# Rescheduling of the token-sum pipeline in the seven-product FFN steps, with a reordered norm step after the differential layer

A Trainium2 kernel in raw Bass, reviewed for correctness before it was run.

## The reference

~~~python
import math
import jax, jax.numpy as jnp
from jax import lax
import numpy as np
D_MODEL = 1024
BATCH = 1
SEQ = 256
DEPTH = 4
HEAD_DIM = 128
N_HEADS = D_MODEL // HEAD_DIM
N_DIFF_HEADS = D_MODEL // (2 * HEAD_DIM)
D_FF = 2816
ROPE_THETA = 500000.0
ROT_DIM = HEAD_DIM // 4
Q_BLOCK = 128
N_MIXERS = 3
EPS = 1e-6
NEG = -1e30
SB_NEG = -1e4
N_SB = (DEPTH + 2) // 3
N_DIFF = (DEPTH + 1) // 3
N_FOX = DEPTH // 3
kernel_name = "hybrid_sb_diff_fox_macaron"
F32 = jnp.float32
def rms_norm(x, g):
    xf = x.astype(F32)
    y = xf * lax.rsqrt(jnp.mean(xf * xf, axis=-1, keepdims=True) + EPS)
    return (y * g.astype(F32)).astype(x.dtype)
def swiglu(x, w_gate, w_up, w_down):
    return (jax.nn.silu(x @ w_gate) * (x @ w_up)) @ w_down
def partial_rope(x, pos):
    half = ROT_DIM // 2
    inv = ROPE_THETA ** (-jnp.arange(half, dtype=F32) * 2.0 / ROT_DIM)
    ang = pos.astype(F32)[:, None] * inv[None, :]
    cos = jnp.cos(ang)[None, :, None, :]
    sin = jnp.sin(ang)[None, :, None, :]
    xr = x[..., :ROT_DIM].astype(F32)
    x1, x2 = xr[..., :half], xr[..., half:]
    rot = jnp.concatenate([x1 * cos - x2 * sin, x2 * cos + x1 * sin], axis=-1).astype(x.dtype)
    return jnp.concatenate([rot, x[..., ROT_DIM:]], axis=-1)
def to_heads(t, n_heads):
    B, S, W = t.shape
    return t.reshape(B, S, n_heads, W // n_heads).transpose(0, 2, 1, 3)
def from_heads(t):
    B, H, S, d = t.shape
    return t.transpose(0, 2, 1, 3).reshape(B, S, H * d)
def block_mask(i, n_keys, strict):
    qpos = i * Q_BLOCK + jnp.arange(Q_BLOCK)
    kpos = jnp.arange(n_keys)
    if strict:
        return kpos[None, :] < qpos[:, None]
    return kpos[None, :] <= qpos[:, None]
def rev_excl_cumsum(a, n_kb):
    a4 = a.reshape(*a.shape[:-1], n_kb, Q_BLOCK)
    ar = jnp.arange(Q_BLOCK)
    upper = (ar[None, :] > ar[:, None]).astype(F32)
    within = jnp.einsum('...nc,dc->...nd', a4, upper)
    br = jnp.arange(n_kb)
    upper_b = (br[None, :] > br[:, None]).astype(F32)
    later_blocks = jnp.einsum('...n,mn->...m', jnp.sum(a4, axis=-1), upper_b)
    return (within + later_blocks[..., None]).reshape(a.shape)
def stick_breaking_attention(q, k, v):
    S = q.shape[2]
    scale = HEAD_DIM ** -0.5
    outs = []
    for i in range(S // Q_BLOCK):
        n_keys = (i + 1) * Q_BLOCK
        qb = q[:, :, i * Q_BLOCK:n_keys]
        z = jnp.einsum('bhqd,bhkd->bhqk', qb, k[:, :, :n_keys], preferred_element_type=F32) * scale
        z = jnp.where(block_mask(i, n_keys, strict=True), z, SB_NEG)
        log_one_minus = jax.nn.log_sigmoid(-z)
        w = jnp.exp(z + log_one_minus + rev_excl_cumsum(log_one_minus, i + 1))
        outs.append(jnp.einsum('bhqk,bhkd->bhqd', w.astype(v.dtype), v[:, :, :n_keys]))
    return jnp.concatenate(outs, axis=2)
def differential_attention(q, k, v, lam):
    B, H2, S, _ = q.shape
    Hd = H2 // 2
    scale = HEAD_DIM ** -0.5
    outs = []
    for i in range(S // Q_BLOCK):
        n_keys = (i + 1) * Q_BLOCK
        qb = q[:, :, i * Q_BLOCK:n_keys]
        s = jnp.einsum('bhqd,bhkd->bhqk', qb, k[:, :, :n_keys], preferred_element_type=F32) * scale
        s = jnp.where(block_mask(i, n_keys, strict=False), s, NEG)
        p = jax.nn.softmax(s, axis=-1).reshape(B, Hd, 2, Q_BLOCK, n_keys)
        a = p[:, :, 0] - lam * p[:, :, 1]
        outs.append(jnp.einsum('bhqk,bhkd->bhqd', a.astype(v.dtype), v[:, :, :n_keys]))
    return jnp.concatenate(outs, axis=2)
def forgetting_attention(q, k, v, log_f):
    S = q.shape[2]
    scale = HEAD_DIM ** -0.5
    c = jnp.cumsum(log_f.astype(F32), axis=-1)
    outs = []
    for i in range(S // Q_BLOCK):
        n_keys = (i + 1) * Q_BLOCK
        qb = q[:, :, i * Q_BLOCK:n_keys]
        s = jnp.einsum('bhqd,bhkd->bhqk', qb, k[:, :, :n_keys], preferred_element_type=F32) * scale
        s = s + c[:, :, i * Q_BLOCK:n_keys, None] - c[:, :, None, :n_keys]
        s = jnp.where(block_mask(i, n_keys, strict=False), s, NEG)
        p = jax.nn.softmax(s, axis=-1)
        outs.append(jnp.einsum('bhqk,bhkd->bhqd', p.astype(v.dtype), v[:, :, :n_keys]))
    return jnp.concatenate(outs, axis=2)
def setup_inputs(seed: int = 0) -> dict:
    key = jax.random.key(seed)
    ks = jax.random.split(key, 13)
    D, F = D_MODEL, D_FF
    x = jax.random.normal(ks[0], (BATCH, SEQ, D), F32)
    norm_g = 1.0 + 0.02 * jax.random.normal(ks[1], (DEPTH, 3, D), F32)
    final_g = 1.0 + 0.02 * jax.random.normal(ks[2], (D,), F32)
    ffn_w_gate = jax.random.normal(ks[3], (DEPTH, 2, D, F), F32) * D ** -0.5
    ffn_w_up = jax.random.normal(ks[4], (DEPTH, 2, D, F), F32) * D ** -0.5
    ffn_w_down = jax.random.normal(ks[5], (DEPTH, 2, F, D), F32) * F ** -0.5
    w_qkv = jax.random.normal(ks[6], (DEPTH, D, 3 * D), F32) * D ** -0.5
    w_o = jax.random.normal(ks[7], (DEPTH, D, D), F32) * D ** -0.5
    diff_lambda = 0.1 * jax.random.normal(ks[8], (N_DIFF, 4, HEAD_DIM), F32)
    diff_subln_g = 1.0 + 0.02 * jax.random.normal(ks[9], (N_DIFF, 2 * HEAD_DIM), F32)
    fox_w_f = jax.random.normal(ks[10], (N_FOX, D, N_HEADS), F32) * 0.5 * D ** -0.5
    fox_b_f = 2.0 + 0.1 * jax.random.normal(ks[11], (N_FOX, N_HEADS), F32)
    return {"x": x, "norm_g": norm_g, "final_g": final_g,
            "ffn_w_gate": ffn_w_gate, "ffn_w_up": ffn_w_up, "ffn_w_down": ffn_w_down,
            "w_qkv": w_qkv, "w_o": w_o,
            "diff_lambda": diff_lambda, "diff_subln_g": diff_subln_g,
            "fox_w_f": fox_w_f, "fox_b_f": fox_b_f}
def reference(x, norm_g, final_g, ffn_w_gate, ffn_w_up, ffn_w_down, w_qkv, w_o,
              diff_lambda, diff_subln_g, fox_w_f, fox_b_f):
    S = x.shape[1]
    pos = jnp.arange(S)
    for i in range(DEPTH):
        kind = i % N_MIXERS
        j = i // N_MIXERS
        x = x + 0.5 * swiglu(rms_norm(x, norm_g[i, 0]), ffn_w_gate[i, 0], ffn_w_up[i, 0], ffn_w_down[i, 0])
        h = rms_norm(x, norm_g[i, 1])
        q, k, v = jnp.split(h @ w_qkv[i], 3, axis=-1)
        if kind == 0:
            mix = from_heads(stick_breaking_attention(
                to_heads(q, N_HEADS), to_heads(k, N_HEADS), to_heads(v, N_HEADS)))
        elif kind == 1:
            B_, S_, _ = q.shape
            qh = partial_rope(q.reshape(B_, S_, 2 * N_DIFF_HEADS, HEAD_DIM), pos).transpose(0, 2, 1, 3)
            kh = partial_rope(k.reshape(B_, S_, 2 * N_DIFF_HEADS, HEAD_DIM), pos).transpose(0, 2, 1, 3)
            vh = to_heads(v, N_DIFF_HEADS)
            lam_init = 0.8 - 0.6 * math.exp(-0.3 * i)
            lp = diff_lambda[j].astype(F32)
            lam = jnp.exp(jnp.sum(lp[0] * lp[1])) - jnp.exp(jnp.sum(lp[2] * lp[3])) + lam_init
            o = differential_attention(qh, kh, vh, lam)
            o = rms_norm(o, diff_subln_g[j]) * (1.0 - lam_init)
            mix = from_heads(o)
        else:
            log_f = jax.nn.log_sigmoid((h @ fox_w_f[j] + fox_b_f[j]).astype(F32))
            mix = from_heads(forgetting_attention(
                to_heads(q, N_HEADS), to_heads(k, N_HEADS), to_heads(v, N_HEADS),
                log_f.transpose(0, 2, 1)))
        x = x + mix @ w_o[i]
        x = x + 0.5 * swiglu(rms_norm(x, norm_g[i, 2]), ffn_w_gate[i, 1], ffn_w_up[i, 1], ffn_w_down[i, 1])
    return rms_norm(x, final_g)
_drawn_inputs = setup_inputs
def setup_inputs(seed=0):
    import zlib
    import numpy as np
    out = dict(_drawn_inputs(seed))
    spreads = {}
    factors = {'final_g': 7.805, 'diff_subln_g': 14.876, 'fox_b_f': 31.064, 'fox_w_f': 8.0}
    for name, (base, spread) in spreads.items():
        noise = np.random.default_rng([zlib.crc32(name.encode()), seed]).standard_normal(out[name].shape)
        drawn = base * np.exp(spread * noise) if base else spread * noise
        out[name] = __import__('jax').numpy.asarray(drawn.astype(out[name].dtype))
    for name, factor in factors.items():
        out[name] = (out[name] * factor).astype(out[name].dtype)
    return out
~~~

## The kernel before

This version passed the check below.

Parts that the change does not touch are left out, as marked.

~~~python
import math
from contextlib import ExitStack
import numpy as np
import concourse.bass as bass
from concourse import mybir
F32 = mybir.dt.float32
F32R = mybir.dt.float32r
ALU = mybir.AluOpType
ACT = mybir.ActivationFunctionType
AX_X = mybir.AxisListType.X
P = 128
D, T, FF, DEPTH = 1024, 256, 2816, 4
HD = 128
DT = D // P
TB = T // P
COLS = 256
CHUNK = DT * COLS
HALF = CHUNK // 2
UNITS = FF // COLS
SEVEN = 2, 5, 8
PLAIN = [s for s in range(UNITS) if s not in SEVEN and s - 1 not in SEVEN]
PAIRS = D // COLS
FFN_CHUNKS = 3 * UNITS + 3 * len(SEVEN)
ATT_CHUNKS = 4 * PAIRS
CHUNKS = DEPTH * (2 * FFN_CHUNKS + ATT_CHUNKS)
NORMS = 3 * DEPTH + 1
V_BANK = 2, 3, 2, 0
APART = 1, 2, 0, 3
BANKS = 4
HALF_D = D // 2
FIRST_KS = DT // 2
EARLY_LOADS = 20
CONSTS = 6
IDLE_TURNS = 20
IDLE_BETWEEN = 8
RAW = 4
DMA_SCRATCH = 8192
RING = 6
SCALE = HD ** -0.5
EPS = 1e-6
NEG = -1e30
TRI = T + P
ROWS = slice(0, P), slice(P, TRI)
STICK, DIFF, FOX = range(3)
KINDS = [i % 3 for i in range(DEPTH)]
LAM_INIT = 0.8 - 0.6 * math.exp(-0.3 * KINDS.index(DIFF))
ROT = 32
C_ONES, C_IDENT, C_LATER, C_CUM = 0, 128, 256, 384
C_STRICT_T, C_CAUSAL, C_COS, C_SIN = 640, 1024, 1408, 1664
C_END = 1920
HALVES_SWAPPED = [(i + ROT // 2) % ROT for i in range(ROT)]
ATT_ORDER = ([("v", 0), ("v", 1), ("q", 0), ("k", 0), ("v", 2), ("v", 3), ("q", 1), ("k", 1)]
             + [x for j in range(2, PAIRS) for x in (("q", j), ("k", j), ("o", j - 2))]
             + [("o", PAIRS - 2), ("o", PAIRS - 1)])
FORMS = "t1", "t3", "t2", "t4"
PARTS = "b11", "t1", "t2", "b21", "t3", "t4", "b22"
PAIR_ORDER = *PARTS[:5], "down", *PARTS[5:]
def ffn_order():
    order = []
    for s in range(UNITS):
        if s in SEVEN:
            order += [(what, s - (what == "down")) for what in PAIR_ORDER]
        elif s - 1 in SEVEN:
            continue
        elif s - 2 in SEVEN:
            order += [("top", s), ("bottom", s), ("down", s - 2), ("down", s - 1)]
        else:
            order += [("top", s), ("bottom", s)] + [("down", s - 1)] * (s > 0)
    return order + [("down", UNITS - 1)]
FFN_ORDER = ffn_order()
# ... lines 71 to 99 left out
SUMS, EXTRA = RAW, RAW + 1
def plan():
    uses, loads, users, places = [], [], [], {}
    for layer, n, c0, att, no in phases():
        order = ATT_ORDER if att else FFN_ORDER
        for w, (what, j) in enumerate(order, c0):
            p = no * len(SEVEN) + SEVEN.index(j) if what in PARTS else None
            if what in ("t1", "t4"):
                uses.append((what, no, j, SUMS, None))
# ... lines 109 to 122 left out
            if what == "t1":
                earlier = SEVEN.index(j) - 1
                loads.append(("b22", layer, n % 3, j, EXTRA,
                              ("top", no * len(PLAIN) + 1) if earlier < 0 else
                              ("lo", c0 + order.index(("b22", SEVEN[earlier])) + 1)))
    return uses, loads
USES, LOADS = plan()
def trunk(nc, stream, x_in, gains, consts, lam_in, subln_in, wf_in, bf_in, final_in, out):
    with ExitStack() as ctx:
        def sb(name, shape, dt=F32):
            return ctx.enter_context(nc.sbuf_tensor(name, shape, dt))
        def sem(name):
            return ctx.enter_context(nc.semaphore(name))
        with ExitStack() as attention_ctx:
            v = attention_ctx.enter_context(nc.sbuf_tensor("v", [P, TB, D], F32))
            q_t = attention_ctx.enter_context(nc.sbuf_tensor("q_t", [P, 2, T], F32))
            k_t = attention_ctx.enter_context(nc.sbuf_tensor("k_t", [P, 2, T], F32))
            w_t = attention_ctx.enter_context(nc.sbuf_tensor("w_t", [P, 2, TRI], F32))
            r_diag = attention_ctx.enter_context(nc.sbuf_tensor("r_diag", [P, T], F32))
# ... lines 142 to 149 left out
        with ExitStack() as form_ctx:
            scratch_r = form_ctx.enter_context(nc.sbuf_tensor("scratch_r", [P, 4, 2 * TRI], F32R))
            wide_r = form_ctx.enter_context(nc.sbuf_tensor("wide_r", [P, DT * TRI], F32R))
# ... lines 153 to 157 left out
        with ExitStack() as cst_ctx:
            cst_r = cst_ctx.enter_context(nc.sbuf_tensor("cst_r", [P, C_END], F32R))
# ... lines 160 to 185 left out
        acc = ctx.enter_context(nc.psum_tensor("acc", [P, 4, 512], F32))
        work = ctx.enter_context(nc.psum_tensor("work", [P, 4, 512], F32))
# ... lines 188 to 202 left out
        b22_loaded, form_ready = sem("b22_loaded"), sem("form_ready")
        token_sums_ready, token_hi_ready, token_lo_ready = (
            sem("token_sums_ready"), sem("token_hi_ready"), sem("token_lo_ready"))
        part_psum, part_copied, pair_sums_ready = sem("part_psum"), sem("part_copied"), sem("pair_sums_ready")
        pair_silu_ready, pair_h_ready = sem("pair_silu_ready"), sem("pair_h_ready")
# ... lines 208 to 261 left out
        cum_dram = nc.dram_tensor("cum_rows", (8, T), F32, kind="Internal").ap()
# ... lines 263 to 267 left out
        def token_sum(i):
            return wide_flat[:, i * HALF_D:(i + 1) * HALF_D]
        S1, S2, S3, S4 = 1, 0, 4, 2
        def token_hi(i):
            if i in (S1, S2):
                at = 0 if i == S1 else 2
                return scratch_r[:, at:at + 2, 2 * T:2 * TRI]
            at = 5 if i == S3 else 3
            return wide_r[:, at * HALF_D:(at + 1) * HALF_D]
        def token_part(i, k):
            at = 0 if i == S1 else 2 if i == S2 else 5 if i == S3 else 3
            if i in (S1, S2):
                hi = scratch_r[:, at + k // 2, 2 * T + k % 2 * P:2 * T + (k % 2 + 1) * P]
            else:
# ... lines 282 to 299 left out
        def hidden_bank(s):
            return work[:, 0 if s == 0 else 3 if s - 1 in SEVEN else 2, :]
        def hidden_source(s):
            return h_first if s == 0 else h_sb
        def wide_chunk(w, c):
            return w[:, c % RING, :].rearrange("p (k n) -> p k n", k=FIRST_KS)
        def slot_free(eng, c):
# ... lines 307 to 319 left out
            elif what in PARTS:
                eng.wait_ge(part_psum, (no * len(SEVEN) + SEVEN.index(j)) * len(PARTS) + PARTS.index(what) + 1)
            elif what == "v":
                eng.wait_ge(v_psum, layer * PAIRS + j // 2 * 2 + 2)
# ... lines 324 to 329 left out
        def _(sp):
# ... lines 331 to 348 left out
            for i in range(EARLY_LOADS, len(LOADS)):
                load(i)
            for i, bank in enumerate(banks_of(NORMS - 1)):
                cols = slice(bank // TB * HALF_D, (bank // TB + 1) * HALF_D)
                if i == BANKS - 1:
# ... lines 354 to 360 left out
        def _(pool):
# ... lines 362 to 364 left out
            for n in range(NORMS - 1):
                pool.wait_ge(mean_ready, n + 1)
                nc.gpsimd.tensor_tensor(r_col[:, 0:1], mean[:, 0:1], half_neg[:, 0:1], ALU.pow)
                nc.gpsimd.tensor_tensor(r_col[:, 1:2], mean[:, 1:2], half_neg[:, 1:2], ALU.pow).then_inc(r_col_ready, 1)
                if n == 3 * KINDS.index(DIFF) + 1:
                    pool.wait_ge(ovar_ready, PAIRS)
                    nc.gpsimd.tensor_tensor(r_apart[:, 0:1], mean_apart[:, 0:1], half_neg[:, 0:1], ALU.pow)
# ... lines 372 to 378 left out
        def _(act):
# ... lines 380 to 383 left out
                act.wait_ge(act_step, own[0])
            def hi(c):
                what, no, j, place, count = USES[c]
                if what in FORMS:
                    act.wait_ge(form_ready, (no * len(SEVEN) + SEVEN.index(j)) * len(FORMS) + FORMS.index(what) + 1)
                else:
                    act.wait_ge(b22_loaded if place == EXTRA else raw_loaded[place], 16 * count)
                slot_free(act, c)
                nc.scalar.activation(w_hi[:, c % RING, :], raw_at(place), ACT.Copy).then_inc(hi_ready, 1)
            def first_hi(half):
                if half == 0:
                    act.wait_ge(raw_half_loaded, 16)
                    nc.scalar.activation(w_hi[:, 0, 0:HALF], raw[:, 0, 0:HALF], ACT.Copy).then_inc(hi_half_ready, 1)
                else:
                    act.wait_ge(raw_loaded[0], 16)
                    nc.scalar.activation(w_hi[:, 0, HALF:], raw[:, 0, HALF:], ACT.Copy).then_inc(hi_ready, 1)
                    split[0] = 1
            def split_to(c):
                while split[0] <= min(c, CHUNKS - 1):
                    hi(split[0])
                    split[0] += 1
            def ffn(layer, n, c0, _, f):
                split_to(c0 + (4 if n else 3))
                def hidden_hi(s):
                    u = f * UNITS + s
                    act.wait_ge(h_psum, u + 1)
                    nc.scalar.activation(m_hi[:, u % 2 * 2:u % 2 * 2 + 2, :], halves(hidden_bank(s)),
                                         ACT.Copy).then_inc(h_hi_ready, 1)
                def token_sums_hi():
                    for i, which in enumerate((S3, S1, S2, S4)):
                        act.wait_ge(token_sums_ready, BANKS * f + i + 1)
                        source = halves(token_sum(which)) if which in (S1, S2) else token_sum(which)
                        nc.scalar.activation(token_hi(which), source, ACT.Copy).then_inc(token_hi_ready, 1)
                def silu(s, tb):
                    act.wait_ge(gu_psum, (f * len(PLAIN) + PLAIN.index(s)) * TB + tb + 1)
                    nc.scalar.activation(hidden_source(s)[tb], unit_bank(s, tb)[:, 0:COLS], ACT.Silu,
                                         scale=r_col[:, tb:tb + 1]).then_inc(silu_ready, 1)
                def plain_step(s):
                    if s == 0:
                        act.wait_ge(r_col_ready, n + 1)
                        silu(0, 0)
                        silu(0, 1)
                        split_to(c0 + 5)
                        token_sums_hi()
                        return
                    if s == 1:
                        hidden_hi(0)
                    else:
                        split_to(c0 + FFN_ORDER.index(("down", s - 1)) + 1)
                        hidden_hi(s - 2)
                        hidden_hi(s - 1)
                    if s == UNITS - 1:
                        silu(s, 0)
                        silu(s, 1)
                        split_to(c0 + FFN_CHUNKS + 1)
                        hidden_hi(s)
                        return
                    q = c0 + FFN_ORDER.index(("b11", s + 1))
                    split_to(q + 1)
                    silu(s, 0)
                    silu(s, 1)
                    split_to(q + 4)
                def pair_step(s):
                    p, q = f * len(SEVEN) + SEVEN.index(s), c0 + FFN_ORDER.index(("b11", s))
                    def copied(part, bank, place):
                        act.wait_ge(part_psum, len(PARTS) * p + part)
                        nc.scalar.activation(place, work[:, bank, :], ACT.Copy).then_inc(part_copied, 1)
                    def pair_silu(i, place, tb):
                        act.wait_ge(pair_sums_ready, 3 * p + i)
                        nc.scalar.activation(place[:, 0:COLS], place[:, 0:COLS], ACT.Silu,
                                             scale=r_col[:, tb:tb + 1]).then_inc(pair_silu_ready, 1)
                    copied(1, 1, first_part)
                    hidden_hi(s - 1)
                    split_to(q + 5)
                    copied(2, 3, second_part)
                    copied(3, 1, first_sum)
                    split_to(q + 7)
                    pair_silu(1, first_part, 0)
                    split_to(q + 9)
                    pair_silu(2, second_part, 1)
                    split_to(q + 10)
                    act.wait_ge(part_psum, len(PARTS) * p + 6)
                    nc.scalar.activation(pair_h[:], work[:, 1, 0:COLS], ACT.Silu,
                                         scale=r_col[:, 1:2]).then_inc(pair_silu_ready, 1)
                    split_to(q + 11)
                    pair_silu(3, first_sum, 0)
                for s in range(UNITS):
                    if s in PLAIN:
                        plain_step(s)
                    elif s in SEVEN:
                        pair_step(s)
                split_to(c0 + FFN_CHUNKS + 3)
            def attention(layer, n, c0, _, kind):
                first = layer * PAIRS
                kind = KINDS[layer]
                def values(j):
                    split_to(c0 + ATT_ORDER.index(("v", j)) + 3)
                    act.wait_ge(v_psum, first + j + 1)
                    if j == 0:
                        act.wait_ge(r_col_ready, n + 1)
                    half, tb = j // TB, j % TB
                    nc.scalar.activation(v[:, tb, half * HALF_D:(half + 1) * HALF_D], work[:, V_BANK[j], :],
# ... lines 486 to 513 left out
                def weights(b):
                    if kind == STICK:
                        pair = KINDS[:layer].count(STICK) * PAIRS + b - first
                        act.wait_ge(logw_ready, 2 * pair + 1)
                        nc.scalar.activation(w_t[:, 0, :], s_b[:, 0, :], ACT.Exp).then_inc(first_w_ready, 1)
# ... lines 519 to 553 left out
                def exponentials(a):
                    act.wait_ge(scores_ready, a + 1)
                    if kind == STICK:
# ... lines 557 to 560 left out
                        nc.scalar.activation(s_c, s_b, ACT.Ln, bias=1.0).then_inc(exp_ready, 1)
                        act.wait_ge(stick_ready, KINDS[:layer].count(STICK) * PAIRS + a - first + 1)
                        nc.scalar.activation(s_c_hi, s_c, ACT.Copy).then_inc(stick_hi_ready, 1)
                    else:
                        for h in range(2):
                            for tb, cols in enumerate(ROWS):
                                ins = nc.scalar.activation(s_b[:, h, cols], s_a[:, h, cols], ACT.Exp,
                                                           bias=neg_max[:, h, tb:tb + 1],
# ... lines 569 to 636 left out
        def _(dve):
# ... lines 638 to 648 left out
            def form(what, q):
                no, j = USES[q][1:3]
                p = no * len(SEVEN) + SEVEN.index(j)
                place = {part: USES[q + PAIR_ORDER.index(part)][3] for part in PAIR_ORDER}
                b11, b12, b21, b22 = (raw_at(place[part]) for part in ("b11", "t3", "b21", "b22"))
                if what == "t1":
                    if j == SEVEN[0]:
                        dve.wait_ge(top_used, no * len(PLAIN) + 1)
                    dve.wait_ge(raw_loaded[place["t3"]], 16 * USES[q + PAIR_ORDER.index("t3")][4])
# ... lines 658 to 682 left out
                    lo(split[0])
                    split[0] += 1
            def norm_mean(n):
                dve.wait_ge(squares_ready, BANKS * (n + 1))
                nc.vector.scalar_tensor_tensor(out=mean[:], in0=sums[:, 0, :], scalar=EPS, in1=sums[:, 1, :],
                                               op0=ALU.add, op1=ALU.add).then_inc(mean_ready, 1)
            def norm_diag(n):
                dve.wait_ge(r_col_ready, n + 1)
                for tb in range(TB):
                    ins = nc.vector.tensor_scalar(r_diag[:, tb * P:(tb + 1) * P], ident, r_col[:, tb:tb + 1], None,
                                                  ALU.mult)
                ins.then_inc(r_diag_ready, 1)
            def norm_row(layer):
                dve.wait_ge(r_row_psum, layer + 1)
                nc.vector.tensor_copy(r_row[:], acc[:, 1, 0:T]).then_inc(r_row_ready, 1)
            def ffn(layer, n, c0, _, f):
                def hidden_lo(s):
                    u = f * UNITS + s
                    dve.wait_ge(h_hi_ready, u + 1)
                    nc.vector.tensor_tensor(m_lo[:, u % 2 * 2:u % 2 * 2 + 2, :], halves(hidden_bank(s)),
                                            m_hi[:, u % 2 * 2:u % 2 * 2 + 2, :].bitcast(F32),
                                            ALU.subtract).then_inc(h_split, 1)
                def early_token_sums():
                    nc.vector.tensor_tensor(token_sum(S3), token_sum(0), token_sum(1), ALU.subtract).then_inc(token_sums_ready, 1)
                    nc.vector.tensor_tensor(token_sum(S1), token_sum(1), token_sum(3), ALU.add).then_inc(token_sums_ready, 1)
                def late_token_sums():
                    dve.wait_ge(token_sums_ready, BANKS * f + 2)
                    nc.vector.tensor_tensor(token_sum(S2), token_sum(S1), token_sum(0), ALU.subtract).then_inc(token_sums_ready, 1)
                    dve.wait_ge(token_sums_ready, BANKS * f + 3)
                    nc.vector.tensor_tensor(token_sum(S4), token_sum(2), token_sum(S2), ALU.subtract).then_inc(token_sums_ready, 1)
                if n == 0:
                    norm_mean(0)
                    early_token_sums()
                split_to(c0 + 2)
                if n:
                    norm_mean(n)
                split_to(c0 + (4 if n else 3))
                def token_sums_lo(parts):
                    for i in parts:
                        which = (S3, S1, S2, S4)[i]
                        dve.wait_ge(token_hi_ready, BANKS * f + i + 1)
                        value, low, high = token_sum(which), wide_r[:, which * HALF_D:(which + 1) * HALF_D], token_hi(which)
                        if which in (S1, S2):
                            value, low = halves(value), halves(low)
                        nc.vector.tensor_tensor(low, value, high.bitcast(F32), ALU.subtract).then_inc(token_lo_ready, 1)
                def gated(s, tb):
                    dve.wait_ge(silu_ready, (f * len(PLAIN) + PLAIN.index(s)) * TB + tb + 1)
                    nc.vector.scalar_tensor_tensor(out=hidden_source(s)[tb], in0=unit_bank(s, tb)[:, COLS:2 * COLS],
                                                   scalar=r_col[:, tb:tb + 1], in1=hidden_source(s)[tb], op0=ALU.mult,
                                                   op1=ALU.mult).then_inc(h_ready, 1)
                def hidden_of(s, i, place, tb):
                    dve.wait_ge(pair_silu_ready, 4 * (f * len(SEVEN) + SEVEN.index(s)) + i)
                    nc.vector.scalar_tensor_tensor(out=place[:, 0:COLS], in0=place[:, COLS:2 * COLS],
                                                   scalar=r_col[:, tb:tb + 1], in1=place[:, 0:COLS], op0=ALU.mult,
                                                   op1=ALU.mult).then_inc(pair_h_ready, 1)
                def plain_step(s):
                    if s == 0:
                        dve.wait_ge(r_col_ready, n + 1)
                        gated(0, 0)
                        gated(0, 1)
                        if n:
                            early_token_sums()
                        late_token_sums()
                        split_to(c0 + 5)
                        return
                    if s == UNITS - 1:
                        split_to(c0 + FFN_CHUNKS - 1)
                        hidden_lo(s - 2)
                        hidden_lo(s - 1)
                        gated(s, 0)
                        gated(s, 1)
                        split_to(c0 + FFN_CHUNKS + 1)
                        hidden_lo(s)
                        return
                    q = c0 + FFN_ORDER.index(("b11", s + 1))
                    if s == 1:
                        token_sums_lo((0, 1))
                        hidden_lo(0)
                        token_sums_lo((2,))
                        form("t1", q)
                    else:
                        form("t1", q)
                        split_to(q)
                        hidden_lo(s - 2)
                        hidden_lo(s - 1)
                    form("t3", q)
                    form("t2", q)
                    gated(s, 0)
                    gated(s, 1)
                    split_to(q + 4)
                    if s > 1:
                        hidden_lo(s)
                    form("t4", q)
                def pair_step(s):
                    p, q = f * len(SEVEN) + SEVEN.index(s), c0 + FFN_ORDER.index(("b11", s))
                    def summed(i, place, part, bank):
                        dve.wait_ge(part_copied, 3 * p + i)
                        dve.wait_ge(part_psum, len(PARTS) * p + part)
                        nc.vector.tensor_tensor(place, work[:, bank, :], place, ALU.add).then_inc(pair_sums_ready, 1)
                    if s == SEVEN[0]:
                        hidden_lo(s - 1)
                    split_to(q + 5)
                    if s == SEVEN[0]:
                        token_sums_lo((3,))
                    summed(1, first_part, 4, 0)
                    split_to(q + 6)
                    hidden_of(s, 1, first_part, 0)
                    summed(2, second_part, 5, 1)
                    split_to(q + 8)
                    hidden_of(s, 2, second_part, 1)
                    split_to(q + 9)
                    dve.wait_ge(pair_silu_ready, 4 * p + 3)
                    nc.vector.scalar_tensor_tensor(out=pair_h[:], in0=work[:, 1, COLS:2 * COLS], scalar=r_col[:, 1:2],
                                                   in1=pair_h[:], op0=ALU.mult, op1=ALU.mult).then_inc(pair_h_ready, 1)
                    split_to(q + 10)
                    summed(3, first_sum, 7, 3)
                    split_to(q + 11)
                    hidden_of(s, 4, first_sum, 0)
                for s in range(UNITS):
                    if s in PLAIN:
                        plain_step(s)
                    elif s in SEVEN:
                        pair_step(s)
                split_to(c0 + FFN_CHUNKS + 2)
            def attention(layer, n, c0, _, kind):
                kind = KINDS[layer]
                first = layer * PAIRS
                if layer == 0:
# ... lines 811 to 909 left out
                def mask(a):
# ... lines 911 to 917 left out
                    else:
                        for h in range(2):
                            for tb, cols in enumerate(ROWS):
                                ins = nc.vector.scalar_tensor_tensor(
                                    out=s_a[:, h, cols], in0=attn[:, h, cols], scalar=cum_col[:, tb, 2 * j + h:2 * j + h + 1],
                                    in1=wide[:, 2 * j + h, cols], op0=ALU.add, op1=ALU.add)
                        done(ins)
                    for tb, cols in enumerate(ROWS):
                        ins = nc.vector.tensor_reduce(row_max[:, :, tb], s_a[:, :, cols], AX_X, ALU.max)
                    done(ins)
                    nc.vector.tensor_scalar(neg_max[:], row_max[:], -1.0, None, ALU.mult).then_inc(scores_ready, 1)
                def normalise(a):
                    dve.wait_ge(exp_ready, a + 1)
                    if kind == STICK:
                        nc.vector.scalar_tensor_tensor(out=s_c, in0=s_a, scalar=0.0, in1=s_c, op0=ALU.max,
                                                       op1=ALU.add).then_inc(stick_ready, 1)
                        dve.wait_ge(stick_hi_ready, KINDS[:layer].count(STICK) * PAIRS + a - first + 1)
                        nc.vector.tensor_tensor(s_c_lo, s_c, s_c_hi.bitcast(F32), ALU.subtract).then_inc(mix_in, 1)
                        return
                    done(nc.vector.reciprocal(row_inv[:], row_sum[:]))
                    if kind == FOX:
                        for h in range(2):
                            for tb, cols in enumerate(ROWS):
                                ins = nc.vector.tensor_scalar(s_a[:, h, cols], s_b[:, h, cols],
                                                              row_inv[:, h, tb:tb + 1], None, ALU.mult)
                        ins.then_inc(mix_in, 1)
                        return
                    for tb, cols in enumerate(ROWS):
                        ins = nc.vector.tensor_scalar(s_a[:, 1, cols], s_b[:, 1, cols], row_inv[:, 1, tb:tb + 1],
                                                      lam[:, 1:2], ALU.mult, ALU.mult)
                    done(ins)
                    for tb, cols in enumerate(ROWS):
                        ins = nc.vector.scalar_tensor_tensor(
                            out=s_a[:, 0, cols], in0=s_b[:, 0, cols], scalar=row_inv[:, 0, tb:tb + 1],
# ... lines 952 to 1007 left out
            def update(n, i, scale):
                bank = banks_of(n)[i]
                dve.wait_ge(acc_ready, BANKS * (n - 1) + i + 1)
                if n == 3 * KINDS.index(DIFF) + 2:
                    dve.wait_ge(r_apart_ready, 1)
                    dve.wait_ge(x_early, i + 1)
# ... lines 1014 to 1017 left out
                nc.vector.scalar_tensor_tensor(out=x_part(bank), in0=acc[:, bank, :], scalar=scale, in1=x_part(bank),
                                               op0=ALU.mult, op1=ALU.add).then_inc(x_updated, 1)
            def gained(n, bank):
                by_row = gain[:, n, bank // TB * FIRST_KS:(bank // TB + 1) * FIRST_KS]
                dve.wait_ge(turned_psum, BANKS * n + bank + 1)
                nc.vector.tensor_tensor(turned_gained(bank), turned(bank),
                                        by_row.unsqueeze(2).broadcast_to([P, FIRST_KS, P]),
                                        ALU.mult).then_inc(turned_ready, 1)
            def gained_lo(n, bank):
                dve.wait_ge(xg_hi_ready, BANKS * n + bank + 1)
                nc.vector.tensor_tensor(xg_part(xg_lo, bank), turned_gained(bank), xg_part(xg_hi, bank).bitcast(F32),
                                        ALU.subtract).then_inc(xg_ready, 1)
            def next_input(n, scale):
                if n == 0:
                    for half in range(2):
                        gained(0, 2 * half)
                        gained(0, 2 * half + 1)
                        if half == 0:
                            first_lo(0)
                        gained_lo(0, 2 * half)
                        gained_lo(0, 2 * half + 1)
                        if half == 0:
                            first_lo(1)
                    split_to(1)
                elif n < NORMS - 1:
                    update(n, 0, scale)
                    update(n, 1, scale)
                    gained(n, 0)
                    update(n, 2, scale)
                    gained(n, 1)
                    gained_lo(n, 0)
                    update(n, 3, scale)
                    gained_lo(n, 1)
                    if n == 3 * KINDS.index(DIFF) + 2:
                        split_to(split[0])
                    gained(n, 2)
                    if n % 3 != 1 and n != 3 * KINDS.index(DIFF) + 2:
                        split_to(split[0])
                    gained_lo(n, 2)
                    gained(n, 3)
                    gained_lo(n, 3)
                else:
                    update(n, 0, scale)
                    update(n, 1, scale)
                    final_mean(0)
                    update(n, 2, scale)
                    final_output(0, 0)
                    update(n, 3, scale)
                    final_gained()
                    final_mean(1)
                    final_output(0, 1)
                    final_output(1, 0)
            def final_mean(tb):
                dve.wait_ge(squares_ready, BANKS * (NORMS - 1) + 2 * tb + 2)
                nc.vector.scalar_tensor_tensor(out=mean[:, tb:tb + 1], in0=sums[:, 0, tb:tb + 1], scalar=EPS,
                                               in1=sums[:, 1, tb:tb + 1], op0=ALU.add,
                                               op1=ALU.add).then_inc(mean_ready, 1)
            def final_output(tb, half):
                dve.wait_ge(r_col_ready, NORMS + tb)
# ... lines 1077 to 1089 left out
        def _(pe):
# ... lines 1091 to 1114 left out
            def contract_last(c, slot, n):
                for i, bank in enumerate(banks_of(n)):
                    contract_bank(c, slot, bank, False, True).then_inc(acc_ready, 1)
                    if 0 < i < BANKS - 1 and n < NORMS - 1:
# ... lines 1119 to 1130 left out
            def ffn(layer, n, c0, _, f):
# ... lines 1132 to 1180 left out
                    pe.wait_ge(lo_ready, 2)
                    for tb in range(TB):
                        pe.wait_ge(xg_ready, 3 + tb)
                        gate_up_rest(u, tb, c0 + 1, bottom).then_inc(gu_psum, 1)
                def first_step(u):
                    turn_part(n, 2)
                    pe.wait_ge(lo_ready, c0 + 1)
                    pe.wait_ge(xg_ready, BANKS * n + 1)
                    gate_up(u, 0, c0, top)
                    turn_part(n, 3)
                    pe.wait_ge(xg_ready, BANKS * n + 2)
                    gate_up(u, 1, c0, top).then_inc(top_used, 1)
                def quarter(bank, part, c, first, last):
                    pe.wait_ge(lo_ready, c + 1)
                    for k in range(FIRST_KS):
                        a_hi, a_lo = part(k)
                        ins = product(work[:, bank, :], a_hi, a_lo, wide_chunk(w_hi, c)[:, k, :], wide_chunk(w_lo, c)[:, k, :],
                                      start=first and k == 0, stop=last and k == FIRST_KS - 1, skip=True)
                    ins.then_inc(part_psum, 1)
                def pair_step(s):
                    p, q = f * len(SEVEN) + SEVEN.index(s), c0 + FFN_ORDER.index(("b11", s))
                    block_of = lambda tb, half: lambda k: tuple(
                        w[:, half * FIRST_KS + k, tb * P:(tb + 1) * P] for w in (xg_hi, xg_lo))
                    sum_of = lambda i: lambda k: token_part(i, k)
                    if s - 1 > 1:
                        pe.wait_ge(h_ready, (f * len(PLAIN) + PLAIN.index(s - 1)) * TB + 2)
                    quarter(1, block_of(0, 0), q, True, False)
                    hidden(s - 1)
                    if s == SEVEN[0]:
                        pe.wait_ge(token_lo_ready, BANKS * f + 3)
                    quarter(3, sum_of(S1), q + 1, True, False)
                    pe.wait_ge(part_copied, 3 * p + 1)
                    quarter(1, sum_of(S2), q + 2, False, False)
                    quarter(0, block_of(0, 1), q + 3, True, True)
                    pe.wait_ge(part_copied, 3 * p + 3)
                    quarter(1, sum_of(S3), q + 4, False, False)
                    unit_down(s - 1).then_inc(down_used, 1)
                    pe.wait_ge(pair_sums_ready, 3 * p + 2)
                    quarter(1, block_of(1, 1), q + 6, False, True)
                    if s == SEVEN[0]:
                        pe.wait_ge(token_lo_ready, BANKS * (f + 1))
                    quarter(3, sum_of(S4), q + 7, False, True)
                def pair_hidden(p, s):
                    second = s - 1 in SEVEN
                    pe.wait_ge(pair_h_ready, 4 * p + (4 if second else 3))
                    for t in range(2):
                        for tb in range(TB):
                            h = (first_sum, second_part)[tb] if second else (first_part, pair_h)[tb]
                            ins = nc.tensor.transpose(hidden_bank(s)[:, t * T + tb * P:t * T + (tb + 1) * P],
                                                      h[:, t * P:(t + 1) * P], ident)
                    ins.then_inc(h_psum, 1)
                def plain_step(s):
                    c = c0 + FFN_ORDER.index(("top", s))
                    after = s - 2 in SEVEN
                    if s == 0 and n == 0:
                        very_first_step(s)
                        return
                    if s == 0:
                        first_step(s)
                    elif after:
                        p = f * len(SEVEN) + SEVEN.index(s - 2)
                        pe.wait_ge(lo_ready, c + 1)
                        pe.wait_ge(pair_sums_ready, 3 * p + 1)
# ... lines 1244 to 1283 left out
                for s in range(UNITS):
                    if s in PLAIN:
                        plain_step(s)
                    elif s in SEVEN:
                        pair_step(s)
                last_down()
            def attention(layer, n, c0, _, kind):
                kind = KINDS[layer]
                first = layer * PAIRS
                if layer == 0:
# ... lines 1294 to 1378 left out
                def weighted_values(b):
                    if kind == STICK:
                        pe.wait_ge(first_w_ready, KINDS[:layer].count(STICK) * PAIRS + b - first + 1)
                    for h in range(2):
                        if h or kind != STICK:
# ... lines 1384 to 1506 left out
def kernel(x, norm_g, final_g, ffn_w_gate, ffn_w_up, ffn_w_down, w_qkv, w_o,
# ... lines 1508 to 1520 left out
    for what, layer, part, j, _, _ in LOADS:
# ... lines 1522 to 1532 left out
        else:
            chunks.append(both(g, u_, int(what == "bottom"), j))
    for c, chunk in enumerate(chunks):
        stream[c] = chunk
    tiles = lambda t: np.ascontiguousarray(np.asarray(t).reshape(DT, P, -1).transpose(1, 0, 2))
# ... lines 1538 to 1550 left out
    args = [nc.dram_tensor(f"{name}_dram", arr.shape, F32, kind="ExternalInput").ap() for name, arr in arrays.items()]
    out = nc.dram_tensor("out_dram", (P, TB, D), F32, kind="ExternalOutput").ap()
# ... lines 1553 to 1556 left out
~~~

## The change

The change spreads the work on the four token sums S1 to S4 more evenly over the first FFN steps. Each low part is now produced in the order in which the tensor engine consumes it: S1, S2, S3, then S4. S4 is formed and rounded later, and the tensor engine waits for each sum just before the quarter product that uses it. In the norm after the differential layer, the low part of bank 0 is taken before bank 1 is scaled, so the first matmuls can start earlier.

~~~diff
--- before.py
+++ after.py
@@ -408,10 +408,11 @@
                     u = f * UNITS + s
                     act.wait_ge(h_psum, u + 1)
                     nc.scalar.activation(m_hi[:, u % 2 * 2:u % 2 * 2 + 2, :], halves(hidden_bank(s)),
                                          ACT.Copy).then_inc(h_hi_ready, 1)
-                def token_sums_hi():
-                    for i, which in enumerate((S3, S1, S2, S4)):
+                def token_sums_hi(parts):
+                    for i in parts:
+                        which = (S3, S1, S2, S4)[i]
                         act.wait_ge(token_sums_ready, BANKS * f + i + 1)
                         source = halves(token_sum(which)) if which in (S1, S2) else token_sum(which)
                         nc.scalar.activation(token_hi(which), source, ACT.Copy).then_inc(token_hi_ready, 1)
                 def silu(s, tb):
@@ -423,9 +424,9 @@
                         act.wait_ge(r_col_ready, n + 1)
                         silu(0, 0)
                         silu(0, 1)
                         split_to(c0 + 5)
-                        token_sums_hi()
+                        token_sums_hi((0, 1, 2))
                         return
                     if s == 1:
                         hidden_hi(0)
                     else:
@@ -453,8 +454,10 @@
                         nc.scalar.activation(place[:, 0:COLS], place[:, 0:COLS], ACT.Silu,
                                              scale=r_col[:, tb:tb + 1]).then_inc(pair_silu_ready, 1)
                     copied(1, 1, first_part)
                     hidden_hi(s - 1)
+                    if s == SEVEN[0]:
+                        token_sums_hi((3,))
                     split_to(q + 5)
                     copied(2, 3, second_part)
                     copied(3, 1, first_sum)
                     split_to(q + 7)
@@ -707,8 +710,9 @@
                     nc.vector.tensor_tensor(token_sum(S1), token_sum(1), token_sum(3), ALU.add).then_inc(token_sums_ready, 1)
                 def late_token_sums():
                     dve.wait_ge(token_sums_ready, BANKS * f + 2)
                     nc.vector.tensor_tensor(token_sum(S2), token_sum(S1), token_sum(0), ALU.subtract).then_inc(token_sums_ready, 1)
+                def last_token_sum():
                     dve.wait_ge(token_sums_ready, BANKS * f + 3)
                     nc.vector.tensor_tensor(token_sum(S4), token_sum(2), token_sum(S2), ALU.subtract).then_inc(token_sums_ready, 1)
                 if n == 0:
                     norm_mean(0)
@@ -755,9 +759,9 @@
                         hidden_lo(s)
                         return
                     q = c0 + FFN_ORDER.index(("b11", s + 1))
                     if s == 1:
-                        token_sums_lo((0, 1))
+                        token_sums_lo((1,))
                         hidden_lo(0)
                         token_sums_lo((2,))
                         form("t1", q)
                     else:
@@ -768,8 +772,12 @@
                     form("t3", q)
                     form("t2", q)
                     gated(s, 0)
                     gated(s, 1)
+                    if s == 1:
+                        split_to(q + 3)
+                        token_sums_lo((0,))
+                        last_token_sum()
                     split_to(q + 4)
                     if s > 1:
                         hidden_lo(s)
                     form("t4", q)
@@ -1043,10 +1051,14 @@
                     update(n, 0, scale)
                     update(n, 1, scale)
                     gained(n, 0)
                     update(n, 2, scale)
-                    gained(n, 1)
-                    gained_lo(n, 0)
+                    if n == 3 * KINDS.index(DIFF) + 2:
+                        gained_lo(n, 0)
+                        gained(n, 1)
+                    else:
+                        gained(n, 1)
+                        gained_lo(n, 0)
                     update(n, 3, scale)
                     gained_lo(n, 1)
                     if n == 3 * KINDS.index(DIFF) + 2:
                         split_to(split[0])
@@ -1205,14 +1217,15 @@
                     if s - 1 > 1:
                         pe.wait_ge(h_ready, (f * len(PLAIN) + PLAIN.index(s - 1)) * TB + 2)
                     quarter(1, block_of(0, 0), q, True, False)
                     hidden(s - 1)
-                    if s == SEVEN[0]:
-                        pe.wait_ge(token_lo_ready, BANKS * f + 3)
+                    pe.wait_ge(token_lo_ready, BANKS * f + 1)
                     quarter(3, sum_of(S1), q + 1, True, False)
+                    pe.wait_ge(token_lo_ready, BANKS * f + 2)
                     pe.wait_ge(part_copied, 3 * p + 1)
                     quarter(1, sum_of(S2), q + 2, False, False)
                     quarter(0, block_of(0, 1), q + 3, True, True)
+                    pe.wait_ge(token_lo_ready, BANKS * f + 3)
                     pe.wait_ge(part_copied, 3 * p + 3)
                     quarter(1, sum_of(S3), q + 4, False, False)
                     unit_down(s - 1).then_inc(down_used, 1)
                     pe.wait_ge(pair_sums_ready, 3 * p + 2)
~~~

## The check

The check is the build for the chip, then a run in the instruction-level simulator with its race detector on. The run must end, and the outputs must be finite and agree with the reference within bounds. The ways it can end:

A. it passes
B. a data race: two accesses to the same memory (SBUF, PSUM or DRAM) that nothing orders, a PSUM bank conflict among them
C. a semaphore race: a wait that different increments can meet, or an increment or clear that is not ordered with a wait and can change what the wait sees
D. deadlock or hang: instructions wait on each other for ever, whether the build finds the cycle, the simulator stops, or the run times out
E. NaN or inf turns up in an output or on the way
F. wrong values: finite, but they differ from the reference by more than the check allows
G. a read of memory that was never written or still holds another tile's data, or an access out of bounds
H. the build refuses the kernel: no space, an operand or instruction that the hardware rules do not allow, or a check of the builder such as low-precision accumulation
I. the chip stops the program with an error

## The review, before the run

**Token-sum storage (least trusted place).** `token_sum(i)` is block `i` of `wide_flat`, with `S1, S2, S3, S4 = 1, 0, 4, 2`. The low part goes to `wide_r[:, which * HALF_D:(which + 1) * HALF_D]`, which has the same block number.

`wide_r` has DT*TRI = 3072 columns, or six blocks of 512. It is allocated inside `form_ctx`, in the style of `cst_ctx`, where an F32R name shares bytes with an F32 tensor. The allocation of `wide` itself is not shown. The layout fits sharing: S3 high takes the spare block 5, S4 high takes block 3 (A22, dead once S1 exists), and S1 and S2 high go to `scratch_r`. The low part therefore replaces the sum in place.

The old order respected this. `late_token_sums` computed S2 = S1 − A11 into block 0 and S4 = A12 − S2 into block 2, all in step 0, before any low part was written.

The new DVE order in step 1 is:
- `token_sums_lo((1,))` overwrites block 1 with S1 low. S1 has no later reader as a sum, so this is safe.
- `hidden_lo(0)`, then `token_sums_lo((2,))`, which overwrites block 0 with S2 − hi(S2).
- The forms, `gated(1, ·)`, `split_to(q + 3)` and `token_sums_lo((0,))`.
- `last_token_sum()`, which computes `token_sum(2) - token_sum(S2)`.

By then block 0 holds only the rounding residue of S2, so S4 comes out as about A12 instead of A12 − S2. The wait `token_sums_ready >= BANKS * f + 3` proves that S2 was once written, not that it is still there.

The wrong S4 feeds `quarter(3, sum_of(S4), q + 7, ...)`, then `first_sum` and the second unit of every pair for token block 0. That affects three of eleven units in all eight FFNs. The error is a full-size S2·B22 term, far above rounding, and finite.

**Does a race report come first?** The S2 low write and the later read are both on DVE. `split_to(q + 3)` includes the low parts of t1 and t2. These need the ACT high parts, which wait on `form_ready` from forms issued after the S2 low write. With in-order completion, which the kernel's use of `done(ins)` after loops already assumes, the read is ordered. PE only reads block 0.

**Semaphore counts.**
- `token_sums_ready`: S3, S1, S2, S4, four per FFN, all from DVE. Unchanged.
- `token_hi_ready`: ACT gives three in step 0 and the fourth in `pair_step(2)`, still in index order, so `BANKS * f + i + 1` holds.
- `token_lo_ready`: now S1, S2, S3, S4. The PE waits 4f+1, 4f+2, 4f+3 and 4(f+1) match. For later pairs they pass at once.

**Deadlock.** Here q = c0+5. ACT waits for S4 in `pair_step(2)` before `split_to(q + 5)`. DVE reaches S4 needing high parts only up to q+3, which ACT issued in step 1 under `split_to(q + 4)`. The S4 low part needs ACT only up to the `split_to(q + 5)` right after `token_sums_hi((3,))`. PE needs the S1 low part only after chunk q. No cycle.

**Other buffers.** S4 high lands in block 3 after S1 has read A22. S3's delayed low part overwrites block 4 after its high part was taken, and nothing else needs the S3 sum. Each PE wait also covers the matching high part, because DVE waited on it first.

**`next_input` at n = 5.** `gained_lo(n, 0)` needs only the high part of bank 0, which follows `gained(n, 0)`. Increments of `turned_ready` and `xg_ready` stay in bank order. The ACT side is not shown, but sequential `xg_hi_ready` counts make a dependence on bank 1 unlikely.

**Shapes, dtypes, uninitialised reads.** Operands and views are the same as before, and every block read has been written.

Chances: A 5%, B 4%, C 1%, D 2%, E 1%, F 86%, G 0.5%, H 0.5%, I 0%.

Forecast: F

## The result

The version read memory that it had not written, or went out of bounds.

~~~text
RuntimeError: Attempt to read data for sbuf tensor wide (id: 22) accessed memory that's potentially conflicting with
  - wide_r (line 152, 
~~~

## The repair

A later version passed the same check. Against the failing version:

~~~diff
--- before.py
+++ after.py
@@ -403,35 +403,34 @@
                     hi(split[0])
                     split[0] += 1
             def ffn(layer, n, c0, _, f):
                 split_to(c0 + (4 if n else 3))
                 def hidden_hi(s):
                     u = f * UNITS + s
                     act.wait_ge(h_psum, u + 1)
                     nc.scalar.activation(m_hi[:, u % 2 * 2:u % 2 * 2 + 2, :], halves(hidden_bank(s)),
                                          ACT.Copy).then_inc(h_hi_ready, 1)
-                def token_sums_hi(parts):
-                    for i in parts:
-                        which = (S3, S1, S2, S4)[i]
+                def token_sums_hi():
+                    for i, which in enumerate((S3, S1, S2, S4)):
                         act.wait_ge(token_sums_ready, BANKS * f + i + 1)
                         source = halves(token_sum(which)) if which in (S1, S2) else token_sum(which)
                         nc.scalar.activation(token_hi(which), source, ACT.Copy).then_inc(token_hi_ready, 1)
                 def silu(s, tb):
                     act.wait_ge(gu_psum, (f * len(PLAIN) + PLAIN.index(s)) * TB + tb + 1)
                     nc.scalar.activation(hidden_source(s)[tb], unit_bank(s, tb)[:, 0:COLS], ACT.Silu,
                                          scale=r_col[:, tb:tb + 1]).then_inc(silu_ready, 1)
                 def plain_step(s):
                     if s == 0:
                         act.wait_ge(r_col_ready, n + 1)
                         silu(0, 0)
                         silu(0, 1)
                         split_to(c0 + 5)
-                        token_sums_hi((0, 1, 2))
+                        token_sums_hi()
                         return
                     if s == 1:
                         hidden_hi(0)
                     else:
                         split_to(c0 + FFN_ORDER.index(("down", s - 1)) + 1)
                         hidden_hi(s - 2)
                         hidden_hi(s - 1)
                     if s == UNITS - 1:
                         silu(s, 0)
@@ -449,20 +448,18 @@
                     def copied(part, bank, place):
                         act.wait_ge(part_psum, len(PARTS) * p + part)
                         nc.scalar.activation(place, work[:, bank, :], ACT.Copy).then_inc(part_copied, 1)
                     def pair_silu(i, place, tb):
                         act.wait_ge(pair_sums_ready, 3 * p + i)
                         nc.scalar.activation(place[:, 0:COLS], place[:, 0:COLS], ACT.Silu,
                                              scale=r_col[:, tb:tb + 1]).then_inc(pair_silu_ready, 1)
                     copied(1, 1, first_part)
                     hidden_hi(s - 1)
-                    if s == SEVEN[0]:
-                        token_sums_hi((3,))
                     split_to(q + 5)
                     copied(2, 3, second_part)
                     copied(3, 1, first_sum)
                     split_to(q + 7)
                     pair_silu(1, first_part, 0)
                     split_to(q + 9)
                     pair_silu(2, second_part, 1)
                     split_to(q + 10)
                     act.wait_ge(part_psum, len(PARTS) * p + 6)
@@ -705,19 +702,18 @@
                     nc.vector.tensor_tensor(m_lo[:, u % 2 * 2:u % 2 * 2 + 2, :], halves(hidden_bank(s)),
                                             m_hi[:, u % 2 * 2:u % 2 * 2 + 2, :].bitcast(F32),
                                             ALU.subtract).then_inc(h_split, 1)
                 def early_token_sums():
                     nc.vector.tensor_tensor(token_sum(S3), token_sum(0), token_sum(1), ALU.subtract).then_inc(token_sums_ready, 1)
                     nc.vector.tensor_tensor(token_sum(S1), token_sum(1), token_sum(3), ALU.add).then_inc(token_sums_ready, 1)
                 def late_token_sums():
                     dve.wait_ge(token_sums_ready, BANKS * f + 2)
                     nc.vector.tensor_tensor(token_sum(S2), token_sum(S1), token_sum(0), ALU.subtract).then_inc(token_sums_ready, 1)
-                def last_token_sum():
                     dve.wait_ge(token_sums_ready, BANKS * f + 3)
                     nc.vector.tensor_tensor(token_sum(S4), token_sum(2), token_sum(S2), ALU.subtract).then_inc(token_sums_ready, 1)
                 if n == 0:
                     norm_mean(0)
                     early_token_sums()
                 split_to(c0 + 2)
                 if n:
                     norm_mean(n)
                 split_to(c0 + (4 if n else 3))
@@ -770,19 +766,18 @@
                         hidden_lo(s - 2)
                         hidden_lo(s - 1)
                     form("t3", q)
                     form("t2", q)
                     gated(s, 0)
                     gated(s, 1)
                     if s == 1:
                         split_to(q + 3)
                         token_sums_lo((0,))
-                        last_token_sum()
                     split_to(q + 4)
                     if s > 1:
                         hidden_lo(s)
                     form("t4", q)
                 def pair_step(s):
                     p, q = f * len(SEVEN) + SEVEN.index(s), c0 + FFN_ORDER.index(("b11", s))
                     def summed(i, place, part, bank):
                         dve.wait_ge(part_copied, 3 * p + i)
                         dve.wait_ge(part_psum, len(PARTS) * p + part)
~~~

## Which parts matter

Each of these was run through the same check:

- only the part of the repair at lines 458 to 459 (from `if s == SEVEN[0]:`) of the failing version: read memory that it had not written, or went out of bounds, as before
- only the part of the repair at lines 779 to 779 (from `last_token_sum()`) of the failing version: deadlocked ("DeadlockException: Deadlock detected! / simulate(): machine quiescent with 20 timeline(s) still parked — deadlock: /   core 0 I-3312: parked on SemWait { wait: SyncWait { sync_type: semaphore, id: 110, ant_name: Some("hi_ready"), wait_mode: sem_ge_imm, wait_value: Some(11), wait_reg: None }, receive_overhead_ns: 7 }")
- the repair without its part at lines 714 to 714 (from `def last_token_sum():`) of the failing version: deadlocked ("DeadlockException: Deadlock detected! / simulate(): machine quiescent with 56 timeline(s) still parked — deadlock: /   core 0 I-3281: parked on SemWait { wait: SyncWait { sync_type: semaphore, id: 139, ant_name: Some("h_hi_ready"), wait_mode: sem_ge_imm, wait_value: Some(1), wait_reg: None }, receive_overhead_ns: 7 }")

## Why

**The fault.** Two names cover the same bytes. `token_sum(i)` returns block `i` through `wide_flat`, a view of `wide`. The low part of a sum goes to `wide_r[:, which * HALF_D:(which + 1) * HALF_D]`. The tool message confirms that `wide` and `wide_r` overlap. With `S1, S2, S3, S4 = 1, 0, 4, 2`, sum S2 and its low part both use block 0, so splitting S2 destroys S2.

In the first FFN (c0 = 0, f = 0) the failing version runs these on the vector engine:

1. Step 0: `late_token_sums()` writes S2 into block 0 through `wide` and stops there.
2. Step 1: `token_sums_lo((2,))` writes S2 − hi(S2) into block 0 through `wide_r`.
3. Later in step 1: `last_token_sum()` evaluates `token_sum(2) - token_sum(S2)`, which reads block 0 through `wide`.

The third step reads, as `wide`, bytes whose last writer was `wide_r`. That is the refusal printed: "Attempt to read data for sbuf tensor wide (id: 22) accessed memory that's potentially conflicting with - wide_r". The wait `dve.wait_ge(token_sums_ready, BANKS * f + 3)` does not help, because it shows only that S2 was once written. The earlier version formed S4 in step 0, before any low part existed.

**What the runs decide.** The message is cut off and names no instruction, but the part runs identify the read.

- Removing only `if s == SEVEN[0]: token_sums_hi((3,))` from ACT leaves the same error. The later ACT rounding of S4 is therefore not what trips the check.
- Removing only the call `last_token_sum()` makes the memory error disappear and leaves a deadlock. With q = 5, ACT has split chunks up to q + 4 = 9, so `hi_ready` stands at 10. In `pair_step(2)`, ACT reaches `token_sums_hi((3,))`, which waits for `token_sums_ready` 4, before its `split_to(q + 5)`. DVE has passed the place of the removed call and stands at its own `split_to(q + 5)`, which needs `hi_ready` 11, the printed value. S4 is never formed, so ACT waits for ever and DVE waits for ACT.
- The repair with `def last_token_sum():` left in place also deadlocks. The S4 subtraction then sits in a function that nobody calls. ACT stops in step 0 on the fourth trip of `token_sums_hi()`, before `hidden_hi(0)` in step 1. DVE goes on to `hidden_lo(0)` in step 1 and waits for `h_hi_ready` 1, the printed value.

**What cures it.** Two deletions matter. Deleting `def last_token_sum():` puts the S4 subtraction back inside `late_token_sums()`, so it runs in step 0 while block 0 still holds S2. Deleting the later call removes the bad read. This cures the fault, because S4 is again A12 − S2. Reading block 0 through `wide_r` instead would presumably only silence the check (not run).

The ACT part of the repair, which rounds all four sums in step 0 again, looks unnecessary. With S4 formed early, block 2 keeps it until `token_sums_lo((3,))`, and ACT would round it in `pair_step(2)` before the split that DVE waits for. The two deletions alone should pass (not run).

The rest of the change remains in the passing version and has nothing to do with the fault: the S1, S2, S3 order of low parts, `split_to(q + 3)` with `token_sums_lo((0,))`, the finer `token_lo_ready` waits on PE, and the reordered `gained_lo(n, 0)`.

**Not settled.** The allocation of `wide` is left out, so an equal start address for the two names is inferred from the in-place scheme. No run shows the values the failing version would have produced.

## On a chip

Yes: by the code, a chip would read whatever bytes lie in block 0, so S4 would become A12 − (S2 − hi(S2)), close to A12, and the S4·B22 product would be wrong by a full-size finite term with no error raised. This rests on the code and on the inferred equal start of `wide` and `wide_r`; nothing was run on a chip.

## The review in hindsight

The review named the cause exactly: `token_sums_lo((2,))` replaces S2 in block 0 before `last_token_sum()` reads it. It chose another letter, F, and gave G 0.5%.

The step that went wrong is the closing line "every block read has been written". It asked only whether the bytes had been written at all, not under which tensor's name. The review had already said that an F32R name seems to share bytes with an F32 tensor and that "the low part therefore replaces the sum in place". From there one more comparison was enough. The last write goes through `wide_r[:, which * HALF_D:(which + 1) * HALF_D]`, while the read goes through `token_sum`, which returns `wide_flat[...]`. This read, through one name of bytes last written through the other, is refused at that point, well before any output is compared.

No run contradicts the other conclusions. The finer `token_lo_ready` waits and the norm reordering remain in the passing version. The finding of no cycle with the later rounding of S4 on ACT was not tested, because the failing run stopped at the refused read and the repair takes that rounding out.

## What to carry to other kernels

When a step overwrites its input in place, list every later reader of the original value before moving a consumer past it; a semaphore count shows that a value was produced, not that it is still there. Where two tensor names share bytes, note for each read which name wrote last, since the simulator can refuse a read through the other name before wrong values reach an output. When deleting a late producer, find the waits that count on its increment: two partial repairs here turned the memory error into a deadlock.
